# A change to a kernel

A Trainium2 kernel in raw Bass. Each change is traced through the code before it is run; then its result is given, and at the end why.

## The inputs

From the reference program:

~~~python
D_MODEL = 1024
BATCH = 1
SEQ = 256
DEPTH = 2
CTX_LEN = 256
GRID_W = 64
HEAD_DIM = 64
N_GROUPS = 4
GROUP_W = D_MODEL // N_GROUPS
MIX_W = N_GROUPS * GROUP_W
HEADS_PER_GROUP = GROUP_W // HEAD_DIM
CHUNK = 128
DIFF_D = HEAD_DIM // 2
NA_ROWS = 8
NA_COLS = 16
NA_QCOLS = 16
NA_KCOLS = 32
N_EXPERTS = 16
EXPERT_FF = D_MODEL
CAPACITY_FACTOR = 2
ROPE_BASE = 10000.0
EPS = 1e-6
DIFF_Q_BLOCK = 128
A_END = 2 * GROUP_W
B_END = A_END + GROUP_W
C_END = B_END + 3 * GROUP_W
IN_W = C_END + 3 * GROUP_W
N_MIXERS = 2
N_LRU_LAYERS = (DEPTH + 1) // 2
N_POOL_LAYERS = DEPTH // 2
D_FF = 11 * D_MODEL // 4
D_RNN = 5 * D_MODEL // 4
LRU_HEADS = 16
LRU_HEAD_DIM = D_RNN // LRU_HEADS
CONV_WIDTH = 4
LRU_C = 8.0
POOL_WINDOWS = (2, 4, 8, 16)
POOL_GROUPS = len(POOL_WINDOWS)
POOL_GROUP_DIM = D_MODEL // POOL_GROUPS
PLE_DIM = 256
RMS_EPS = 1e-6
_drawn_inputs = setup_inputs
def setup_inputs(seed=0):
    out = dict(first_inputs(seed))
    for name, value in second_inputs(seed + 1).items():
        if name != "x":
            out[name + "_2"] = value
    return out
def setup_inputs(seed=0):
    import zlib
    import numpy as np
    out = dict(_drawn_inputs(seed))
    spreads = {}
    factors = {'norm1_g': 5.895,
     'norm2_g': 5.801,
     'head_out_g': 4.436,
     'sgu_b': 199.858,
     'diff_qn_g': 8.0,
     'diff_kn_g': 8.0,
     'diff_lambda': 3.467,
     'na_qn_g': 8.0,
     'na_kn_g': 8.0,
     'na_rpb': 8.0,
     'lru_conv_b_2': 167.872,
     'lru_b_a_2': 200.0,
     'lru_b_x_2': 200.0,
     'pool_b_2': 56.217,
     'ple_norm_2': 194.432,
     'ffn1_norm_2': 8.0,
     'mix_norm_2': 5.462,
     'lru_w_a_2': 41.592,
     'lru_w_x_2': 23.392,
     'lru_a_param_2': 37.936,
     'pool_scale_2': 6.268,
     'ffn2_norm_2': 8.0,
     'lru_w_in_2': 8.0,
     'lru_conv_w_2': 8.0,
     'lru_w_out_2': 8.0,
     'ple_w_gate_2': 2.841}
    for name, (base, spread) in spreads.items():
        noise = np.random.default_rng([zlib.crc32(name.encode()), seed]).standard_normal(out[name].shape)
        drawn = base * np.exp(spread * noise) if base else spread * noise
        out[name] = jnp.asarray(drawn.astype(out[name].dtype))
    for name, factor in factors.items():
        out[name] = (out[name] * factor).astype(out[name].dtype)
    return out
~~~

## The kernel

This version passes the check below. Parts that the changes do not touch are left out, as marked.

~~~python
from contextlib import ExitStack
import math
import numpy as np
import concourse.bass as bass
from concourse import mybir
F32 = mybir.dt.float32
F32R = mybir.dt.float32r
BF16 = mybir.dt.bfloat16
ALU = mybir.AluOpType
ACT = mybir.ActivationFunctionType
AX = mybir.AxisListType.X
P = 128
# ... lines 13 to 15 left out
LAYERS = 2
POOL_NORM, LAST_NORM = 2 * LAYERS + 4 + 1, 2 * LAYERS + 4 * LAYERS
EPS = 1e-6
HEADS, HEAD = 4, 64
GROUP = HEADS * HEAD
DIFF = HEAD // 2
# ... lines 22 to 24 left out
CAP = 2 * N // EXPERTS
# ... lines 26 to 47 left out
CONST = {"ident": P, "slot_row": CAP, "slot_col": 1, "band_c": P // DIFF, "band_d": P // HEAD, "cos": 4 * DIFF, "sin": 4 * DIFF}
CONST_W = sum(CONST.values())
ATT = {"cs_d": 2 * P, "cos_n": 2 * N, "sin_n": 2 * N, "no_bias": N}
ATT_W = sum(ATT.values())
def columns(parts, name):
    at = 0
    for key, width in parts.items():
        if key == name:
            return slice(at, at + width)
        at += width
    raise KeyError(name)
# ... lines 59 to 68 left out
COUNTS = {
# ... lines 70 to 72 left out
    "qk_turned": 8, "qk_t_act": 4, "qk_t_dve": 4, "sgu_mixed": 1, "sgu_done": 1,
    "fourier_uv": 4, "uv_ready": 4, "fourier_done": 4, "fourier_read": 2,
    "c_bands": 16, "d_bands": 16, "c_scores": 32, "c_max": 32, "c_exp": 32, "c_weights": 16, "c_turned": 16, "c_wt": 16, "c_pv": 16, "c_out": 4,
    "d_scores": 16, "d_max": 16, "d_exp": 16, "d_turned": 16, "d_wt": 16, "d_pv": 16, "d_out": 16,
# ... lines 77 to 85 left out
def before(name, layer):
    return COUNTS[name] * layer
# ... lines 88 to 100 left out
def build(nc, dram, out_t):
    ctx = ExitStack()
    with ctx:
        def sb(name, shape, dt=F32):
            return ctx.enter_context(nc.sbuf_tensor(name, shape, dt))
        sems = {}
        def sem(name):
            if name not in sems:
                sems[name] = ctx.enter_context(nc.semaphore(name))
            return sems[name]
        def large(stack, suffix, dt):
            return [stack.enter_context(nc.sbuf_tensor(name + suffix, shape, dt)) for name, shape in (
# ... lines 113 to 117 left out
        const = sb("const", [P, CONST_W])
# ... lines 119 to 143 left out
        q_band = part(7168, 8192).rearrange("p (b f) -> p b f", b=8)
# ... lines 145 to 148 left out
        qk_t = part(13312, 15360).rearrange("p (b f) -> p b f", b=4)
# ... lines 150 to 161 left out
        def biases(q, h):
            at = rel_bias[:, q, h, :]
            none = 2048 + columns(ATT, "no_bias").start
            return bass.AP(at.tensor, at.offset, [list(at.ap[0]), [none - N * (HEADS * q + h), 2], [1, N]])
        y_sq = att[:, columns(ATT, "cos_n").start:columns(ATT, "sin_n").stop]
# ... lines 167 to 208 left out
        ident = const[:, columns(CONST, "ident")]
        slot_row = const[:, columns(CONST, "slot_row")]
        slot_col = const[:, columns(CONST, "slot_col")]
# ... lines 212 to 217 left out
        Y_PIECES = [(GROUP * i, HEADS, 4 * HEADS * i) for i in range(4)]
# ... lines 219 to 241 left out
        scaled_before = [sum(KT * s for j, (_, s) in enumerate(norms[:i]) if not in_halves(j) and not by_token(j))
# ... lines 243 to 284 left out
        parts_of = [2 if n >= chunk_at["ffn", 0] and f else 1 for n, f in enumerate(halved)]
# ... lines 286 to 297 left out
        for n, floats in enumerate(halved):
# ... lines 299 to 326 left out
        def halve_lead(act, n, j=None):
            for i in range(parts_of[n]) if j is None else (j,):
# ... lines 329 to 331 left out
                act.activation(halves(n)[0][:, at], slot(n)[:, at], ACT.Copy).then_inc(sem("chunk_lead"), 1)
# ... lines 333 to 338 left out
        def units(l):
            return [(q, h) for q in (range(4) if l == 0 else range(2)) for h in range(HEADS)]
        def keys(q):
            return (0, 512) if q < 2 else (256, 256)
        block = ctx.enter_context(nc.Block())
        @block.sync
        def _(sp):
            loaded = sem("setup_loaded")
# ... lines 347 to 349 left out
            sp.dma_start(const[:, :], dram["const"]).then_inc(loaded, 16)
# ... lines 351 to 389 left out
            def load_homes():
                sp.wait_ge(sem("d_pv"), len(units(1)) + before("d_pv", 1))
                for n, i in home_of.items():
# ... lines 393 to 396 left out
                    for j, piece_ in enumerate(HOME_PIECES[i]):
# ... lines 398 to 419 left out
                        load(a + i, "ada_w", SLOT)
                    later_tables()
                else:
                    load(n, "w_in", SLOT)
                for i in range(1, 3):
                    load(n + i, "w_in", SLOT)
                head_tables(l)
                load(n + 3, "w_in", KT * GROUP)
                load(n + 3, "w_in", KT * GROUP, lo=KT * GROUP, first=False)
                load(n + 4, "w_in", KT * GROUP)
                if l == 0:
                    for step in range(1, 5):
                        ada(step)
                for i in range(2):
                    load(chunk_at["w_out", l] + i, "w_out", SLOT)
                if l == 0:
                    for step in range(5, 6):
                        ada(step)
                for e in range(EXPERTS):
                    for c in range(6):
                        if l and e == 0 and c == 3:
                            load_homes()
                        name = ("exp_gate", "exp_up", "exp_down")[c // 2]
                        if expert_chunk(l, e) + c in home_of:
                            read_to[name] += P * SLOT
                        else:
                            load(expert_chunk(l, e) + c, name, SLOT)
                    if l and e == EARLY_PLE:
                        load(chunk_at["ple_proj", 0], "ple_w", 2 * D + 2 * N)
            for l in range(LAYERS):
                ffn(2 * l)
                if l == 0:
                    n = chunk_at["lru", 0]
                    for first, branch in ((n, D_RNN), (n + 5, 0)):
                        for i in range(0, RT, 4):
                            load(first + i // 4, "lru_w", D * min(4, RT - i))
                        if branch:
                            load(n + 3, "lru_w", P * len(PAIRS))
                            load(n + 4, "lru_w", P * len(PAIRS))
                    for i in range(KT // 2):
                        load(n + 8 + i, "lru_w", 2 * RT * P)
                else:
                    load(chunk_at["pool", 0], "pool_w", KT * GROUP + len(POOLS) * WINDOW)
                ffn(2 * l + 1)
                n = chunk_at["ple", l]
                if l:
                    load(chunk_at["ple_proj", l], "ple_w", 2 * D + 2 * N)
                load(n, "ple_w", SLOT)
                load(n + 1, "ple_w", SLOT)
            for lo in (0, KT // 2):
                hi = lo + KT // 2
                sp.wait_ge(sem("norm_scaled"), NORM_END - KT + hi)
# ... lines 472 to 504 stand in the diff
            return part(0, 4096).rearrange("p (k t) -> p k t", k=KT) if i < 4 else \
                part(2560, 4608).rearrange("p (k t) -> p k t", k=KT)
        def norm_pe(pe, release, i):
            width = 2 * N if i == 0 else N
            for lo in range(0, 2 * N, width):
                for k in range(KT):
                    pe.wait_ge(sem("norm_squares"), KT * i + k + 1)
                    mm = pe.matmul(ps[:, 7 if lo else 0, lo:lo + width], mean_w, squares(i)[:, k, lo:lo + width], start=k == 0, stop=k == KT - 1)
                    if k == 0:
                        release(mm)
                mm.then_inc(sem("latent_mean_and_std" if i and lo == 0 else "norm_mean"), 1)
        def norm_mean(pe, release, i):
            pe.wait_ge(sem("square_added"), (KT - 2) * (i - 2 * LAYERS + 1))
            pe.wait_ge(sem("norm_squares"), KT * i + KT)
            out = ps[:, mean_bank(i), 0:N]
            release(pe.matmul(out, mean_w, sq_sum, start=True, stop=False))
            pe.matmul(out, mean_w, squares(i)[:, KT - 1, :], start=False, stop=True).then_inc(sem("norm_mean"), 1)
        def mean_bank(i):
            return 4 if i in (2 * LAYERS + 3, 2 * LAYERS + 7, LAST_NORM) else 0
        def norm_squares(act, i, added):
            width = norms[i][0]
            name, start, tiles = added
            for k in range(KT):
                if k % tiles == 0:
                    act.wait_ge(sem(name), start + k // tiles + 1)
                act.activation(squares(i)[:, k, 0:width], x_res[:, k, 0:width], ACT.Square).then_inc(sem("norm_squares"), 1)
        def norm_act(act, i, rs):
            width = norms[i][0]
            act.wait_ge(sem("norm_mean"), i + 1)
            act.activation(rs[:, 0:width], ps[:, mean_bank(i), 0:width], ACT.Sqrt, bias=eps_col[:, 0:1]).then_inc(sem("norm_std"), 1)
        def norm_act_by_stream(act, i, rs, stream):
            act.wait_ge(*((sem("latent_mean_and_std"), 1) if stream == 0 else (sem("norm_mean"), i + 1)))
            at = slice(N * stream, N * stream + N)
            act.activation(rs[:, at], ps[:, 7 * stream, at], ACT.Sqrt, bias=eps_col[:, 0:1])\
                .then_inc(sem("norm_std" if stream else "latent_mean_and_std"), 1)
        def square(act, i, d):
            act.activation(squares(i)[:, d, :], x_res[:, d, 0:N], ACT.Square).then_inc(sem("norm_squares"), 1)
        def lead(act, d, gain):
            act.activation(h_lead[:, d, :], x_res[:, d, 0:N], ACT.Copy, scale=gain(d)).then_inc(sem("norm_led"), 1)
        def rest(dve, i, d, gain):
            dve.wait_ge(sem("norm_led"), KT * sum(in_halves(j) for j in range(i)) + d + 1)
            dve.scalar_tensor_tensor(h_rest[:, d, :], x_res[:, d, 0:N], gain(d), h_lead[:, d, :],
                                     ALU.mult, ALU.subtract).then_inc(sem("norm_halved"), 1)
        def add_square(dve, i, d, order=range(KT)):
            if d in (0, KT - 1):
                return
            dve.wait_ge(sem("norm_squares"), KT * i + d + 1)
            sums = squares(i)[:, order[0], :] if d == 1 else sq_sum
            dve.tensor_tensor(sq_sum, sums, squares(i)[:, order[d], :], ALU.add).then_inc(sem("square_added"), 1)
            dve.wait_ge(sem("square_added"), (KT - 2) * (i - 2 * LAYERS) + d)
        def norm_gain(name, l):
            g = vec2[:, columns(VEC2, name)]
            return lambda k: g[:, KT * l + k:KT * l + k + 1]
        def head_gain(l):
            return vec1[:, l, columns(VEC1, "head_out_g")]
# ... lines 560 to 570 left out
        def first_lead(act, s, half):
            for k in range(KT // 2 * half, KT // 2 * half + KT // 2):
                act.wait_ge(sem("norm_scaled"), first_order(s, k) + 1)
                act.activation(in_lead[:, k, N * s:N * s + N], in_exact[:, k, N * s:N * s + N], ACT.Copy)\
# ... lines 575 to 597 left out
        def norm_in_dve(dve, link, i, rs, gain, shift):
# ... lines 599 to 606 left out
            for j, (s, k) in enumerate(todo):
# ... lines 608 to 626 left out
        def tokens_of(l, j):
            s, which, a = j // 4, j // 2 % 2, j % 2
            return (which + s) % 2, 2 * s + a, (4, 5, 6, 1, 2, 3, 1, 2)[j]
# ... lines 630 to 649 left out
        @block.tensor
        def _(pe):
# ... lines 652 to 662 left out
            def stay_busy(bank, times):
                one = zeros[:, :]
                four = bass.AP(one.tensor, one.offset, [list(one.ap[0]), [0, 4], list(one.ap[1])])
                for _ in range(times):
# ... lines 667 to 720 left out
            def projection(l):
# ... lines 722 to 728 left out
                def job_product(j, k):
                    c, t, lo, width, _ = jobs[j]
# ... lines 731 to 781 left out
            def fourier_channels(l):
                pe.wait_ge(sem("cs_loaded"), 16 + before("cs_loaded", l))
                tiles = 4 if l == 0 else 2
                pe.wait_ge(sem("qk_t_act"), 2 + before("qk_t_act", l))
                pe.wait_ge(sem("qk_t_dve"), 2 + before("qk_t_dve", l))
                cs = att[:, columns(ATT, "cs_d")]
# ... lines 788 to 792 left out
            def fourier_tokens(l):
# ... lines 794 to 796 left out
                cos_n = att[:, columns(ATT, "cos_n")].rearrange("p (a n) -> p a n", a=2)
                sin_n = att[:, columns(ATT, "sin_n")].rearrange("p (a n) -> p a n", a=2)
                for s in range(2 if l == 0 else 1):
                    if s == 0:
                        pe.wait_ge(sem("sgu_done"), 1 + before("sgu_done", l))
                    for nt in range(2):
                        pe.wait_ge(sem("uv_ready"), 2 * s + 2 + before("uv_ready", l))
                        step = 0
                        for a in range(2):
                            for w, table in enumerate((cos_n, sin_n)):
# ... lines 807 to 819 left out
            def turn_qk(l, which):
                src = (qk_c, qk_d)[which]
                if which == 0:
                    for engine in ("act", "dve"):
                        pe.wait_ge(sem(f"proj_read_{engine}"), sum(j[4] == engine for j in proj_jobs(l)) + before(f"proj_read_{engine}", l))
                pe.wait_ge(sem("qk_ready"), which + 1 + before("qk_ready", l))
                for b in range(4):
# ... lines 827 to 830 left out
                    mm.then_inc(sem("qk_turned"), 1)
            def attention_c(l):
                todo = units(l)
                pe.wait_ge(sem("qk_t_act"), 2 + before("qk_t_act", l))
                pe.wait_ge(sem("qk_t_dve"), 2 + before("qk_t_dve", l))
                def scores(u):
# ... lines 837 to 842 left out
                    pe.wait_ge(sem("c_bands"), u + 1 + before("c_bands", l))
                    for m in range(2):
                        pe.matmul(ps[:, 2 * (u % 3) + m, 0:width], q_band[:, 2 * (u % 4) + m, :],
                                  qk_t[:, 2 + (2 * h + m) // 4, lo:lo + width], start=True, stop=True)\
                            .then_inc(sem("c_scores"), 1)
# ... lines 848 to 851 left out
                for u, (q, h) in enumerate(todo):
# ... lines 853 to 872 left out
            def attention_d(l):
                todo = units(l)
                pe.wait_ge(sem("qk_t_act"), 4 + before("qk_t_act", l))
                pe.wait_ge(sem("qk_t_dve"), 4 + before("qk_t_dve", l))
                def scores(u):
# ... lines 878 to 882 left out
                    pe.wait_ge(sem("d_bands"), u + 1 + before("d_bands", l))
                    pe.matmul(ps[:, u % 3, 0:width], q_band[:, u % 8, :], qk_t[:, 2 + h // 2, lo:lo + width],
                              start=True, stop=True).then_inc(sem("d_scores"), 1)
# ... lines 886 to 895 left out
                for u, (q, h) in enumerate(todo):
# ... lines 897 to 915 left out
            def merge(l):
# ... lines 917 to 920 left out
                for k in range(KT):
# ... lines 922 to 925 left out
                    if k == 4:
                        pe.wait_ge(sem("d_out"), len(units(l)) + before("d_out", l))
# ... lines 928 to 1100 left out
            def experts(l):
# ... lines 1102 to 1104 left out
                for e in range(EXPERTS):
# ... lines 1106 to 1111 left out
                    for which in range(2):
                        for k in range(KT):
                            c = n + 2 * which + k // 4
                            if k % 4 * parts_of[c] % 4 == 0:
                                loaded(pe, c, k % 4 // 2)
                            if k == 0 and which == 0 and e:
                                pe.wait_ge(sem("exp_silu"), e + before("exp_silu", l))
                            if k == 0 and which == 1 and e:
                                pe.wait_ge(sem("exp_hid"), e + before("exp_hid", l))
                            for half in range(2):
                                at = D * (k % 4) + 512 * half
                                mm = expert_product(ps[half * m:half * m + m, which, :], xe[:, k, :], c, at,
# ... lines 1124 to 1126 left out
                        if e == 0 and which < streams:
                            spread_group(l, which)
# ... lines 1129 to 1244 left out
            def lru(norm):
# ... lines 1246 to 1273 left out
                for o in range(RT):
                    mine = [i for i, (a, _) in enumerate(PAIRS) if a == o]
# ... lines 1276 to 1278 left out
                    for which in range(2):
                        for i in mine:
                            mm = pe.matmul(ps[:, 3 + o % 4, N * which:N * which + N],
                                           slot(n + 3 + which)[:, P * i:P * i + P],
# ... lines 1283 to 1374 left out
            pe.wait_ge(sem("setup_loaded"), 16 * 4)
            for l in range(LAYERS):
# ... lines 1377 to 1396 left out
                pe.wait_ge(sem("c_exp"), 2 * len(units(l)) + before("c_exp", l))
# ... lines 1398 to 1416 left out
            for j, d in enumerate(PLE_ORDER):
# ... lines 1418 to 1422 left out
        @block.scalar
        def _(act):
# ... lines 1425 to 1429 left out
            def ada_group(step):
                act.wait_ge(weights_used, chunk_at["ada", step] + 4)
                act.activation(ada_rows, ps[:, 7, :], ACT.Copy).then_inc(sem("ada_rows"), 1)
            def first_ada(half):
                act.wait_ge(weights_used, chunk_at["ada", 0] + 2 * half + 2)
                own = slice(256 * half, 256 * half + 256)
                act.activation(ada_rows[:, own], ps[:, 7, own], ACT.Copy).then_inc(sem("ada_rows"), 1)
            def projection(l, chunks, tiles=range(4)):
                for j, (c, t, lo, width, engine) in enumerate(proj_jobs(l)):
                    if engine != "act" or c not in chunks or t not in tiles:
                        continue
                    act.wait_ge(sem("proj_done"), j + 1 + before("proj_done", l))
                    if c == 2:
                        ins = act.activation(gated[:, t, :], ps[:, j % 6, :], ACT.Gelu_apprx_tanh)
                    elif c < 2:
                        ins = act.activation((qk_c, qk_d)[c][:, t, lo:lo + width], ps[:, j % 6, 0:width], ACT.Copy)
                    else:
                        tokens = 2 * N if l == 0 else N
                        ins = act.activation(fourier_in[:, t, 0:tokens], ps[:, j % 6, 0:tokens], ACT.Copy)
                    ins.then_inc(sem("proj_read_act"), 1)
            def mix_std(lo, hi, width):
                act.activation(mix_ss[:, lo:hi], mix_ss[:, lo:hi], ACT.Sqrt, bias=eps_col[:, 0:1], scale=1.0 / width)\
                    .then_inc(sem("mix_std"), 1)
            def qk_stats(l):
                act.wait_ge(sem("proj_read_act"), 8 + before("proj_read_act", l))
                act.activation(sq_c, qk_c.rearrange("p t f -> p (t f)"), ACT.Square).then_inc(sem("mix_squares"), 1)
                act.wait_ge(sem("mix_sums"), 1 + before("mix_sums", l))
                act.activation(sq_d, qk_d.rearrange("p t f -> p (t f)"), ACT.Square).then_inc(sem("mix_squares"), 1)
                act.wait_ge(sem("mix_sums"), 2 + before("mix_sums", l))
                mix_std(0, 64, DIFF)
                mix_std(64, 96, HEAD)
                halve_lead(act, chunk_at["w_in", l] + 4)
                act.wait_ge(sem("c_normed"), 1 + before("c_normed", l))
                src = qk_c.rearrange("p t f -> p (t f)").rearrange("p (g w e) -> p g w e", w=2, e=8)
                dst = swapped.rearrange("p (g w e) -> p g w e", w=2, e=8)
                for w in range(2):
                    act.activation(dst[:, :, w, :], src[:, :, 1 - w, :], ACT.Copy).then_inc(sem("c_swapped"), 1)
            def gate_stats(l):
                tiles = 4 if l == 0 else 2
                act.wait_ge(sem("proj_read_act"), 8 + tiles + before("proj_read_act", l))
                act.wait_ge(sem("qk_ready"), 1 + before("qk_ready", l))
                act.activation(sq_v[:, 0:GROUP * tiles].rearrange("p (t f) -> p t f", t=tiles),
                               gated[:, 0:tiles, GROUP:2 * GROUP], ACT.Square).then_inc(sem("mix_squares"), 1)
                act.wait_ge(sem("mix_sums"), 3 + before("mix_sums", l))
                mix_std(96, 96 + 4 * tiles, HEAD)
            def read_fourier_uv(l):
                for t in range(4 if l == 0 else 2):
                    act.wait_ge(sem("fourier_uv"), t + 1 + before("fourier_uv", l))
                    if t == 0:
                        act.wait_ge(sem("sgu_done"), 1 + before("sgu_done", l))
                    act.activation(uv_flat[:, t, :], ps[:, t, :], ACT.Copy).then_inc(sem("uv_ready"), 1)
            uv_flat = part(4096, 6144).rearrange("p (t f) -> p t f", t=4)
            def read_qk_t(l, which):
                for b in (0, 2):
# ... lines 1484 to 1489 stand in the diff
                    width = keys(todo[u][0])[1]
                    if u >= 3:
                        act.wait_ge(sem("c_turned"), u - 2 + before("c_turned", l))
                    for m in range(2):
                        i = 2 * u + m
                        act.wait_ge(sem("c_max"), i + 1 + before("c_max", l))
                        act.activation(expo[:, 2 * (u % 3) + m, 0:width], ps[:, 2 * (u % 3) + m, 0:width], ACT.Exp,
                                       bias=c_max[:, i:i + 1], accum_out=c_den[:, i:i + 1]).then_inc(sem("c_exp"), 1)
                act.wait_ge(sem("qk_turned"), 4 + before("qk_turned", l))
                for u in range(3):
                    softmax(u)
                for u, (q, h) in enumerate(todo):
                    width = keys(q)[1]
                    act.wait_ge(sem("c_turned"), u + 1 + before("c_turned", l))
                    if u >= 2:
# ... lines 1505 to 1510 stand in the diff
                todo = units(l)
                def softmax(u):
                    width = keys(todo[u][0])[1]
                    act.wait_ge(sem("d_max"), u + 1 + before("d_max", l))
                    if todo[u][0] < 2:
                        act.activation(expo[:, u % 4, :], expo[:, u % 4, :], ACT.Exp, bias=d_max[:, u:u + 1], scale=-1.0,
                                       accum_out=d_den[:, u:u + 1]).then_inc(sem("d_exp"), 1)
                        return
                    if u >= 4:
                        act.wait_ge(sem("d_turned"), u - 3 + before("d_turned", l))
                    act.activation(expo[:, u % 4, 0:width], ps[:, u % 3, 0:width], ACT.Exp, bias=d_max[:, u:u + 1],
                                   accum_out=d_den[:, u:u + 1]).then_inc(sem("d_exp"), 1)
                softmax(0)
                for u in range(len(todo)):
                    if l == 0 and u in (5, 12):
                        ada_group(3 if u == 5 else 4)
                    if l == 0 and u in (2, 4, 6):
                        y_std(l, u // 2 - 1)
                    if u in (0, 2, 4):
                        y_squares(l, u // 2)
                    if l == 0 and u == len(todo) // 2:
                        halve_lead(act, chunk_at["w_out", l])
                    if u + 1 < len(todo):
                        softmax(u + 1)
                    width = keys(todo[u][0])[1]
                    act.wait_ge(sem("d_turned"), u + 1 + before("d_turned", l))
                    if u >= 2:
# ... lines 1538 to 1543 stand in the diff
                if piece:
                    act.wait_ge(sem("y_sums"), piece + before("y_sums", l))
                if piece == 0:
                    act.wait_ge(sem("sgu_done"), 1 + before("sgu_done", l))
                    act.wait_ge(sem("fourier_read"), tiles // 2 + before("fourier_read", l))
                elif piece == 2:
                    act.wait_ge(sem("c_out"), tiles + before("c_out", l))
                elif piece == 3:
                    act.wait_ge(sem("d_out"), len(units(l)) + before("d_out", l))
                act.activation(y_sq[:, 0:tiles * heads * HEAD].rearrange("p (t f) -> p t f", t=tiles),
                               ycat[:, 0:tiles, lo:lo + heads * HEAD], ACT.Square).then_inc(sem("y_squares"), 1)
            def y_std(l, piece):
                tiles = 4 if l == 0 else 2
                _, heads, at = Y_PIECES[piece]
                act.wait_ge(sem("y_sums"), piece + 1 + before("y_sums", l))
                ss = y_ss[:, at:at + heads * tiles]
                act.activation(ss, ss, ACT.Sqrt, bias=eps_col[:, 0:1], scale=1.0 / HEAD).then_inc(sem("y_std"), 1)
            def lead_of_y(l, tiles_):
                for k in tiles_:
                    act.wait_ge(sem("y_turned"), k + 1 + before("y_turned", l))
                    width = 2 * N if l == 0 else N
                    act.activation(out_lead[:, k, 0:width], ps[:, Y_BANKS[k], 0:width], ACT.Copy,
                                   scale=head_gain(l)[:, k:k + 1]).then_inc(sem("y_t"), 1)
            def route(l):
                tiles = 4 if l == 0 else 2
                act.wait_ge(sem("norm_mean"), 2 * l + 2)
                act.activation(tok_rstd[:, 0:tiles], ps[:, 7, 64:64 + tiles], ACT.Sqrt, bias=eps_col[:, 0:1])\
                    .then_inc(sem("norm_std"), 1)
                act.activation(exp_table, eps_col[:, 0:1], ACT.Exp)
                act.wait_ge(sem("logits_shifted"), 1 + before("logits_shifted", l))
                act.activation(logit[:, 0:EXPERTS * tiles], logit[:, 0:EXPERTS * tiles], ACT.Exp).then_inc(sem("logits_exp"), 1)
                act.wait_ge(sem("tok_rstd"), 1 + before("tok_rstd", l))
                for j in range(2 * tiles):
                    half, t, bank = tokens_of(l, j)
                    act.wait_ge(sem("h_turned"), j + 1 + before("h_turned", l))
                    act.activation(h_tok(l)[:, t, 512 * half:512 * half + 512], ps[:, bank, :], ACT.Copy, scale=tok_rstd[:, t:t + 1])\
                        .then_inc(sem("h_tok_lead"), 1)
                    if j == 5:
                        ada_group(5)
                pick(l, 0)
            def pick(l, half):
                banks = 8 if l == 0 else 4
                for b in range(0, banks, 2):
                    act.wait_ge(sem("gathered"), banks * half + b + 1 + before("gathered", l))
                    out, own = picked_bank(l, b)
                    for k in range(2):
                        col = mod[:, l, 3 * KT + 2 * (b % 4) + k, b // 4:b // 4 + 1]
                        ins = act.activation(out[:, k, :, :], own[:, k, :, :], ACT.Identity, bias=col)
                    ins.then_inc(sem("picked_act"), 1)
            def experts(l):
                m = 2 * CAP if l == 0 else CAP
                streams = m // CAP
                act.wait_ge(sem("spread_rows"), streams + before("spread_rows", l))
                for e in range(EXPERTS):
# ... lines 1598 to 1603 left out
                    if e == 0:
                        for s in range(streams):
                            act.wait_ge(sem("spread"), s + 1 + before("spread", l))
                            act.activation(aff_bc, ps[:, 4:8, 0:N], ACT.Copy).then_inc(sem("aff_copied"), 1)
# ... lines 1608 to 1611 left out
                    act.activation(hid_exp_t[:, 0:8 * m].rearrange("p (b m) -> p b m", b=4), turned, ACT.Copy)\
# ... lines 1613 to 1615 left out
                    for s in range(streams):
                        ins = act.activation((o_lat, o_ctx)[s][32 * j:32 * j + 32, 0:512], ps[32 * s:32 * s + 32, 3, :], ACT.Copy)
                    ins.then_inc(sem("o_read"), 1)
            def ffn_evict(i, c):
# ... lines 1620 to 1623 left out
                act.activation(gates, ps[:, bank:bank + 2, N:2 * N], ACT.Copy).then_inc(sem("ffn_products_rest"), 1)
# ... lines 1625 to 1627 left out
                act.activation(hidden, ps[:, up:up + 2, N:2 * N], ACT.Copy).then_inc(sem("ffn_products_rest"), 1)
# ... lines 1629 to 1631 left out
                act.activation(hid[:, 2 * c:2 * c + 2, 0:N], hidden, ACT.Copy).then_inc(sem("ffn_led"), 1)
# ... lines 1633 to 1636 left out
            def down_rest(i, d):
                if not narrow(i, d):
                    act.wait_ge(sem("ffn_summed"), KT * i + d + 1)
                    act.activation(down_f[:, d % 2, :], ps[:, d, N:2 * N], ACT.Copy).then_inc(sem("ffn_down_rest"), 1)
# ... lines 1641 to 1664 left out
            def lru():
                v = lambda name: vec2[:, columns(VEC2, name)]
# ... lines 1667 to 1681 left out
                for o in range(RT):
                    act.activation(l_a[:, o, :], l_r[:, o, :], ACT.Exp, scale=lru_s[5][:, o:o + 1]).then_inc(sem("lru_a"), 1)
                for o in range(RT):
                    act.activation(l_r[:, o, :], l_r[:, o, :], ACT.Tanh, scale=lru_s[4][:, o:o + 1])\
# ... lines 1686 to 1695 left out
                for o in range(RT):
                    act.wait_ge(sem("lru_out"), o + 1)
                    act.activation(y_lead[:, o, :], l_gate[:, o, :], ACT.Copy).then_inc(sem("lru_led"), 1)
# ... lines 1699 to 1706 left out
            def pool_gains():
                n, gain = chunk_at["pool", 0], norm_gain("mix_norm", 1)
                loaded(act, n)
                for k in range(KT):
                    w = slot(n)[:, GROUP * k:GROUP * k + GROUP]
                    act.activation(w, w, ACT.Copy, scale=gain(k)).then_inc(sem("pool_gained"), 1)
# ... lines 1713 to 1717 left out
            def pooling():
# ... lines 1719 to 1722 left out
                for g in (0, 2):
                    act.wait_ge(sem("pool_mapped"), g + 1)
                    for t in range(2):
                        ins = act.activation(pool_z[:, t, N * g:N * g + N], ps[:, 4 + g, N * t:N * t + N], ACT.Copy,
                                             scale=tok_rstd[:, t:t + 1])
# ... lines 1728 to 1734 left out
            def ple_copies(l):
                for p in range(4):
                    act.wait_ge(sem("ple_proj"), 4 * l + p + 1)
                    act.activation(proj_of(l)[:, 2 * p:2 * p + 2, :], ps[:, 4 + p, :].rearrange("p (d t) -> p d t", d=2), ACT.Copy)\
# ... lines 1739 to 1775 left out
                    act.wait_ge(sem("ple_added"), len(PLE_TILES) * (l + 1))
                    lead(act, 7, gain)
                squares_of(4)
                if following:
                    halve_lead(act, following[1])
            act.wait_ge(sem("setup_loaded"), 16 * 4)
            act.wait_ge(sem("cond_ready"), 1)
            act.activation(cond[:, :, 0:2], cond_in[:, :, :], ACT.Silu).then_inc(sem("cond_ready"), 1)
            act.wait_ge(sem("setup_made"), SETUP["memsets"])
            for l in range(LAYERS):
                if l:
                    act.activation(exp_table, eps_col[:, 0:1], ACT.Sqrt)
                norm_squares(act, 2 * l, ("moe_added", LAST_GROUP + before("moe_added", l - 1), 1) if l else ("setup_loaded", 16 * 4 - 1, KT))
                n, shift = chunk_at["w_in", l], mod[:, l, 0:KT, :]
                if l == 0:
                    act.activation(exp_table, eps_col[:, 0:1], ACT.Sqrt)
                    halve_lead(act, n, 0)
                    norm_act(act, 0, rstd)
                    first_ada(0)
                    first_lead(act, 0, 0)
                    halve_lead(act, n, 1)
                    first_lead(act, 1, 0)
                    first_ada(1)
                    first_lead(act, 0, 1)
                    halve_lead(act, n + 1)
                    first_lead(act, 1, 1)
                    projection(l, (0,))
                    halve_lead(act, n + 2)
                    projection(l, (1,))
                else:
                    norm_act_by_stream(act, 2, rstd, 0)
                    halve_lead(act, n, 1)
                    norm_in_lead(act, 2, shift, (0,), range(2))
                    norm_act_by_stream(act, 2, rstd, 1)
                    norm_in_lead(act, 2, shift, (0,), range(2, KT))
                    halve_lead(act, n + 1)
                    norm_in_lead(act, 2, shift, (1,))
                    projection(l, (0, 1), range(2))
                    halve_lead(act, n + 2)
                    projection(l, (0, 1), range(2, 4))
                halve_lead(act, n + 3)
                if l == 0:
                    act.wait_ge(sem("setup_made"), SETUP["lru_abs"])
                    act.activation(lru_s[1][:, :], lru_s[0][:, :], ACT.Exp, scale=-1.0).then_inc(sem("lam_exp"), 1)
                act.wait_ge(sem("lam_sum"), l + 1)
                act.activation(lam_sum, lam_sum, ACT.Exp).then_inc(sem("lam_exp"), 1)
                qk_stats(l)
                projection(l, (2,))
                gate_stats(l)
                projection(l, (4,))
                read_qk_t(l, 0)
                if l == 0:
# ... lines 1828 to 1836 stand in the diff
                if l:
                    for piece in range(3):
                        y_std(l, piece)
                    y_squares(l, 3)
                    y_std(l, 3)
                    lead_of_y(l, range(KT))
                else:
                    act.activation(exp_table, eps_col[:, 0:1], ACT.Sqrt)
                    y_squares(l, 3)
                    lead_of_y(l, (0, 1))
                    y_std(l, 3)
                    lead_of_y(l, range(2, KT))
                halve_lead(act, chunk_at["w_out", l] + 1)
                norm_squares(act, 2 * l + 1, ("mix_added", before("mix_added", l), 1))
                route(l)
                experts(l)
                if l == 0:
                    halve_lead(act, chunk_at["w_in", 1], 0)
            n, gain, start = chunk_at["ffn", 0], norm_gain("ffn1_norm", 0), LAST_GROUP + before("moe_added", 1)
            halve_lead(act, n, 0)
            for d in range(KT):
                act.wait_ge(sem("moe_added"), start + d + 1)
                lead(act, d, gain)
                if d == 1:
                    halve_lead(act, n, 1)
            for d in range(KT):
                square(act, 2 * LAYERS, d)
            halve_lead(act, n + 1)
            f = [chunk_at["ffn", i] for i in range(2 * LAYERS)]
            ffn(0, 4, norm_gain("mix_norm", 0), (chunk_at["lru", 0], chunk_at["lru", 0] + 1))
            lru()
            ffn(1, 6, norm_gain("ple_norm", 0), (chunk_at["ple", 0], chunk_at["ple", 0] + 1))
            ple(0, 7, norm_gain("ffn1_norm", 1), (f[2], f[2] + 1))
            ffn(2, 8, None, (f[3],))
            pooling()
            ffn(3, 10, norm_gain("ple_norm", 1), (chunk_at["ple_proj", 1], chunk_at["ple", 1]))
            ple(1, 11, None, ())
            norm_act(act, LAST_NORM, rstd2)
        @block.vector
        def _(dve):
            count = [0]
            def link(ins):
                count[0] += 1
                ins.then_inc(sem("dve_chain"), 1)
                dve.wait_ge(sem("dve_chain"), count[0])
            def bc(ap, n):
                return bass.AP(ap.tensor, ap.offset, [list(x) for x in ap.ap] + [[0, n]])
            def bc_mid(ap, n):
                a = [list(x) for x in ap.ap]
                return bass.AP(ap.tensor, ap.offset, a[:-1] + [[0, n]] + a[-1:])
            def ada_group(step):
                l, i = divmod(step, 3)
# ... lines 1889 to 1898 left out
            def first_ada(half):
# ... lines 1900 to 1912 left out
                g = vec1[:, 0, columns(VEC1, "norm1_g")][:, own]
                link(dve.scalar_tensor_tensor(gain1[:, own, :], mod[:, 0, KT + 4 * half:KT + 4 * half + 4, :], 1.0, bc(g, 2),
                                              ALU.add, ALU.mult))
            def gains(l, which):
                dst, at, name = ((gain1, KT, "norm1_g"), (gain2, 4 * KT, "norm2_g"))[which]
                g = vec1[:, l, columns(VEC1, name)]
                link(dve.scalar_tensor_tensor(dst[:, :, :], mod[:, l, at:at + KT, :], 1.0, bc(g, 2), ALU.add, ALU.mult))
            def head_gains(l):
                lam_init = 0.8 - 0.6 * math.exp(-0.3 * l)
                hg = vec1[:, l, columns(VEC1, "head_out_g")][:, 4:6]
                link(dve.tensor_scalar(hg, hg, 1.0 - lam_init, None, ALU.mult))
            def row_constants(l):
                lam_init = 0.8 - 0.6 * math.exp(-0.3 * l)
                dve.wait_ge(sem("rows_loaded"), 32 + before("rows_loaded", l))
                for dst, table, name in ((rope_cos, "cos", "c_gain"), (rope_sin, "sin", "c_gain_swapped")):
                    t = const[:, columns(CONST, table)].rearrange("p (t d) -> p t d", t=4)
                    g = rows[:, columns(ROWS, name)].rearrange("p (w d) -> p w d", w=2)
# ... lines 1930 to 1932 left out
                lam = rows[:, columns(ROWS, "lambda")].rearrange("p (a b d) -> p a b d", a=2, b=2)
# ... lines 1934 to 1940 left out
            def projection(l):
                for j, (c, t, lo, width, engine) in enumerate(proj_jobs(l)):
# ... lines 1943 to 1950 left out
            def qk_norms(l):
# ... lines 1952 to 1955 left out
                for lo, groups, scale in ((0, 8, DIFF ** -0.5), (64, 4, HEAD ** -0.5)):
                    q = mix_ss[:, lo:lo + 8 * groups].rearrange("p (t w g) -> p t w g", t=4, w=2)[:, :, 0, :]
                    link(dve.tensor_scalar(q, q, scale, None, ALU.mult))
# ... lines 1959 to 1973 left out
                g = rows[:, columns(ROWS, "d_gain")].rearrange("p (w d) -> p w d", w=2)
# ... lines 1975 to 1987 left out
            def spatial_gating(l):
# ... lines 1989 to 1991 left out
                b = vec1[:, l, columns(VEC1, "sgu_b")]
# ... lines 1993 to 2003 left out
            def read_qk_t(l, which):
                for b in (1, 3):
                    dve.wait_ge(sem("qk_turned"), 4 * which + b + 1 + before("qk_turned", l))
                    width = 512 if l == 0 or b >= 2 else N
                    dve.tensor_copy(qk_t[:, b, 0:width], ps[:, b, 0:width]).then_inc(sem("qk_t_dve"), 1)
            def attention_c(l):
                todo = units(l)
                def maxima(u):
                    width = keys(todo[u][0])[1]
                    for m in range(2):
                        i = 2 * u + m
                        dve.wait_ge(sem("c_scores"), i + 1 + before("c_scores", l))
# ... lines 2016 to 2036 left out
                for u, (q, h) in enumerate(todo):
# ... lines 2038 to 2044 left out
            def attention_d(l):
                todo = units(l)
                def maximum(u):
                    width = keys(todo[u][0])[1]
                    dve.wait_ge(sem("d_scores"), u + 1 + before("d_scores", l))
# ... lines 2050 to 2084 left out
            def y_sums(l, piece):
                tiles = 4 if l == 0 else 2
                _, heads, at = Y_PIECES[piece]
# ... lines 2088 to 2318 left out
            def softplus_abs():
                a = vec2[:, columns(VEC2, "a_param")]
# ... lines 2321 to 2324 left out
            def softplus_rate():
# ... lines 2326 to 2338 left out
                link(dve.tensor_tensor(pool_bias, vec2[:, columns(VEC2, "pool_b")], vec2[:, columns(VEC2, "pool_scale")], ALU.mult))
            def lru():
                v = lambda name: vec2[:, columns(VEC2, name)]
# ... lines 2342 to 2410 left out
            def pooling():
# ... lines 2412 to 2428 left out
                scale, following = vec2[:, columns(VEC2, "pool_scale")], norm_gain("ffn2_norm", 1)
                for d in range(KT):
# ... lines 2431 to 2434 left out
                    dve.scalar_tensor_tensor(x, ps[:, d // 2, N * (d % 2):N * (d % 2) + N], scale[:, d:d + 1], x,
# ... lines 2436 to 2491 left out
            dve.wait_ge(sem("setup_loaded"), 16 * 4)
# ... lines 2493 to 2581 left out
            final = vec2[:, columns(VEC2, "final_norm")]
# ... lines 2583 to 2590 left out
def host_constants():
    f = np.float32
    tok = np.arange(N)
    const = {
# ... lines 2595 to 2598 left out
    const["band_c"] = np.kron(np.eye(P // DIFF), np.ones((DIFF, 1)))
    const["band_d"] = np.kron(np.eye(P // HEAD), np.ones((HEAD, 1)))
# ... lines 2601 to 2607 left out
    const["cos"] = cos.transpose(1, 0, 2).reshape(P, 4 * DIFF)
    const["sin"] = sin.transpose(1, 0, 2).reshape(P, 4 * DIFF)
    turn = 2 * np.pi * np.outer(tok, tok) / N
    scale = 1.0 / math.sqrt(N * HEAD)
# ... lines 2612 to 2615 left out
    att = {
        "no_bias": np.zeros((P, N)),
        "cos_n": on_partitions(np.cos(turn) * scale),
        "sin_n": on_partitions(-np.sin(turn) * scale),
# ... lines 2620 to 2626 left out
    return {
        "router_sum": np.concatenate([np.eye(EXPERTS, dtype=f), np.zeros((32 - EXPERTS, EXPERTS), f)] * 4),
        "const": packed(const, CONST), "att": packed(att, ATT),
        "expand": np.ascontiguousarray(expand.reshape(64, 512)),
    }
def host_layout(a):
# ... lines 2633 to 2664 left out
    def ffn_pieces(i):
        l, which = divmod(i, 2)
        gate, up, down = (a[f"ffn{which + 1}_w_{w}_2"][l] for w in ("gate", "up", "down"))
# ... lines 2668 to 2736 left out
~~~

## The check

Each version is built for the chip and then run in the instruction-level simulator with its race detector on. The run must end, and the outputs must be finite and agree with the reference within bounds. A version can fail by a data race, a semaphore race, a deadlock, NaN or inf, wrong values, a read of memory that it has not written, or a refusal by the build. The simulator fills memory that was never written with NaN and refuses most reads of bytes that still belong to an earlier tile. The race detector takes semaphore waits and drains, with what follows from them, as order. Queue order serves between TensorE's matmuls and transposes, except in the row-tile case below; on another engine it does not order a compute instruction's write after an earlier compute instruction's read, whatever the distance. It also counts as data races, when nothing orders them, two engines on one PSUM bank and 32-partition quadrant, reads included; two matmuls from different row tiles of one tiling mode into one bank and quadrant; and two Pool instructions in which different Q7 cores both read or both write the same 16 partitions, the cores being counted from each operand's start partition. A wait on an engine's compute instruction covers its earlier compute instructions. Most reads of SBUF or PSUM bytes last written under another tensor's name are refused, padding included.

## Change 1, to the kernel above

~~~diff
--- before.py
+++ after.py
@@ -472,33 +472,6 @@
                 sp.dma_start(out_t[:, N * lo:N * hi].rearrange("p (k t) -> p k t", k=KT // 2), h_buf[:, lo:hi, 0:N])\
                     .then_inc(sem("out_stored"), 16)
             sp.wait_ge(sem("out_stored"), 32)
-        @block.gpsimd
-        def _(pool):
-            for l in range(LAYERS):
-                if l == 0:
-                    pool.wait_ge(sem("setup_loaded"), 16 * 4)
-                pool.wait_ge(sem("qk_t_act"), 1 + before("qk_t_act", l))
-                pool.wait_ge(sem("qk_t_dve"), 1 + before("qk_t_dve", l))
-                band = const[:, columns(CONST, "band_c")]
-                for u, (q, h) in enumerate(units(l)):
-                    if u == 0:
-                        pool.wait_ge(sem("qk_turned"), 4 + before("qk_turned", l))
-                    if u >= 4:
-                        pool.wait_ge(sem("c_scores"), 2 * (u - 3) + before("c_scores", l))
-                    for m in range(2):
-                        g = 2 * h + m
-                        ins = pool.tensor_scalar(q_band[:, 2 * (u % 4) + m, :], qk_t[:, g // 4, P * q:P * q + P],
-                                                 band[:, g % 4:g % 4 + 1], None, ALU.mult)
-                    ins.then_inc(sem("c_bands"), 1)
-                pool.wait_ge(sem("qk_t_act"), 3 + before("qk_t_act", l))
-                pool.wait_ge(sem("qk_t_dve"), 3 + before("qk_t_dve", l))
-                pool.wait_ge(sem("c_scores"), 2 * len(units(l)) + before("c_scores", l))
-                band = const[:, columns(CONST, "band_d")]
-                for u, (q, h) in enumerate(units(l)):
-                    if u >= 8:
-                        pool.wait_ge(sem("d_scores"), u - 7 + before("d_scores", l))
-                    pool.tensor_scalar(q_band[:, u % 8, :], qk_t[:, h // 2, P * q:P * q + P],
-                                       band[:, h % 2:h % 2 + 1], None, ALU.mult).then_inc(sem("d_bands"), 1)
         def squares(i):
             if i == 3:
                 return part(0, 2048).rearrange("p (k t) -> p k t", k=KT)
@@ -1484,6 +1457,32 @@
                     act.wait_ge(sem("qk_turned"), 4 * which + b + 1 + before("qk_turned", l))
                     width = 512 if l == 0 or b >= 2 else N
                     act.activation(qk_t[:, b, 0:width], ps[:, b, 0:width], ACT.Copy).then_inc(sem("qk_t_act"), 1)
+            def c_bands(l, which):
+                band = const[:, columns(CONST, "band_c")]
+                for u in which:
+                    q, h = units(l)[u]
+                    if u == 0:
+                        act.wait_ge(sem("qk_t_act"), 2 + before("qk_t_act", l))
+                        act.wait_ge(sem("qk_t_dve"), 1 + before("qk_t_dve", l))
+                    if u >= 4:
+                        act.wait_ge(sem("c_scores"), 2 * (u - 3) + before("c_scores", l))
+                    for m in range(2):
+                        g = 2 * h + m
+                        ins = act.activation(q_band[:, 2 * (u % 4) + m, :], qk_t[:, g // 4, P * q:P * q + P], ACT.Copy,
+                                             scale=band[:, g % 4:g % 4 + 1])
+                    ins.then_inc(sem("c_bands"), 1)
+            def d_bands(l, which):
+                band = const[:, columns(CONST, "band_d")]
+                for u in which:
+                    q, h = units(l)[u]
+                    if u == 0:
+                        act.wait_ge(sem("qk_t_act"), 4 + before("qk_t_act", l))
+                        act.wait_ge(sem("qk_t_dve"), 3 + before("qk_t_dve", l))
+                        act.wait_ge(sem("c_scores"), 2 * len(units(l)) + before("c_scores", l))
+                    if u >= 8:
+                        act.wait_ge(sem("d_scores"), u - 7 + before("d_scores", l))
+                    act.activation(q_band[:, u % 8, :], qk_t[:, h // 2, P * q:P * q + P], ACT.Copy,
+                                   scale=band[:, h % 2:h % 2 + 1]).then_inc(sem("d_bands"), 1)
             def attention_c(l):
                 todo = units(l)
                 def softmax(u):
@@ -1505,6 +1504,8 @@
                         act.wait_ge(sem("c_pv"), u - 1 + before("c_pv", l))
                     act.activation(w_t[:, u % 2, 0:width // P, :].rearrange("p k f -> p (k f)"), ps[:, 6, 0:width],
                                    ACT.Copy).then_inc(sem("c_wt"), 1)
+                    if u + 4 < len(todo):
+                        c_bands(l, (u + 4,))
                     if u + 3 < len(todo):
                         softmax(u + 3)
             def attention_d(l):
@@ -1538,6 +1539,8 @@
                         act.wait_ge(sem("d_pv"), u - 1 + before("d_pv", l))
                     act.activation(w_t[:, u % 2, 0:width // P, :].rearrange("p k f -> p (k f)"), ps[:, 4 + u % 2, 0:width],
                                    ACT.Copy).then_inc(sem("d_wt"), 1)
+                    if u + 6 < len(todo):
+                        d_bands(l, (u + 6,))
             def y_squares(l, piece):
                 tiles = 4 if l == 0 else 2
                 lo, heads, _ = Y_PIECES[piece]
@@ -1828,9 +1831,11 @@
                     ada_group(1)
                 else:
                     halve_lead(act, chunk_at["w_out", l])
+                c_bands(l, range(4))
                 read_fourier_uv(l)
                 attention_c(l)
                 read_qk_t(l, 1)
+                d_bands(l, range(6))
                 if l == 0:
                     ada_group(2)
                 attention_d(l)
~~~

### Trace

1. The hunks in order.
   - Hunk 1 deletes the whole `@block.gpsimd` program. It wrote `q_band` from `qk_t` and `const`, incremented `c_bands` and `d_bands`, and waited on `setup_loaded`, `qk_t_act`, `qk_t_dve`, `qk_turned`, `c_scores` and `d_scores`.
   - Hunk 2 adds `c_bands` and `d_bands` helpers on the scalar engine, as `ACT.Copy` with a per-partition scale.
   - Hunk 3 issues `c_bands(l, (u + 4,))` in the C loop, before `softmax(u + 3)`.
   - Hunk 4 issues `d_bands(l, (u + 6,))` at the end of each D trip.
   - Hunk 5 places `c_bands(l, range(4))` before `read_fourier_uv`, and `d_bands(l, range(6))` after `read_qk_t(l, 1)`.

2. Are the operands legal? `q_band` and `qk_t` are SBUF views with a 128-element run, and `band[:, g % 4:g % 4 + 1]` is a [P, 1] SBUF column. The Trainium skill, "ScalarE: Activation LUTs", gives scale as an immediate or a [128,1] pointer and lists copy as filler in every table set. The mask values are 0 and 1, so a copy with scale gives the same product as `tensor_scalar` with mult. Bias stays immediate. Values and shapes stand.

3. Are the inputs written before the first read? `const` is loaded by DMA, and the scalar program begins with `act.wait_ge(sem("setup_loaded"), 16 * 4)`, so it is covered.
   - C reads `qk_t[:, g // 4, ...]` with g from 0 to 7, so blocks 0 and 1.
   - The scalar engine writes b = 0, 2 and the vector engine b = 1, 3.
   - `qk_t_act >= 2 + before` covers block 0 on the same engine by completion, and `qk_t_dve >= 1 + before` covers block 1.
   - D waits for 4 and 3. The second pass of block 0 is act count 3 and of block 1 is dve count 3.
   - With counts of 4 per layer, layer 1 waits for 6 and 5, then 8 and 7.
   All reads are covered.

4. Does the semaphore arithmetic hold over `q_band` slots in C? Unit u writes slots 2(u % 4) and 2(u % 4) + 1.
   - u = 0..3 fill slots 0..7 with no score wait.
   - u = 4 waits `c_scores >= 2`, both score products of unit 0.
   - u = 9 waits for 12, units 0..5, and unit 5 owned its slots.
   - u = 15 waits for 24, units 0..11, and unit 11 owned its slots.
   Each write follows the matmul reads by a wait. `c_bands` is incremented once per unit after the second copy, and a wait on an instruction covers its earlier ones. Totals are 16 for layer 0 and 8 for layer 1, as before, so `before("c_bands", 1)` = 16 agrees.

5. Can C deadlock, now that the softmax engine also makes bands?
   - Bands 0..3 are issued first, so scores 0..2 can run and `softmax(0..2)` meet their maxima.
   - At u = 0, after `c_turned >= 1` and the w_t copy, unit 4 waits `c_scores >= 2`, long met. `softmax(3)` needs scores of unit 3, whose band is in the first four.
   - At u = 6, unit 10 waits `c_scores >= 14`. Unit 6's scores came before its softmax, so it is met.
   - At u = 11 unit 15 is made, waiting for 24, and `softmax(14)` follows. At u = 12 no band is made and `softmax(15)` needs only bands through 15.
   PE scores use banks 2(u % 3) + m, so unit u + 3 needs unit u's banks free. Before trip u, bands through u + 3 have been issued. No cycle appears in C.

6. Can D deadlock?
   - `d_bands(l, range(6))` first waits for all `c_scores`, 32 or 16. The attention loop already passed every softmax, so this is met.
   - It waits for dve count 3, produced by the vector engine's `read_qk_t` with `which` = 1 from PE's turned blocks. Neither visible piece needs a later scalar action.
   - At u = 0 unit 6 has no slot wait. At u = 2 unit 8 waits `d_scores >= 1`; at u = 9 unit 15 waits for 8, covering unit 7.
   - `softmax(u + 1)` needs the band of u + 1, at most five ahead of the last issued one. Score banks are u % 3, so PE cannot run far past that.
   - In layer 1 the trips u = 0, 1 make units 6 and 7, eight in all.
   D closes.

7. Do new scalar reads of `qk_t` race with later writes? `read_qk_t(l, 1)` rewrites block 0 on the same queue, which alone is not order. Each band read increments `c_bands`; PE waits on it, scores are read for `c_max`, and every softmax waits on `c_max`. So all C reads are ordered before the rewrite. The vector engine's write of block 1 waits on `qk_turned >= 6`, from PE turns of the second source; the exact PE position is left out, but removing Pool changes only the reader's engine, and the chain still runs through `c_bands`. D reads reach layer 1 through `d_bands`, `d_scores` and `d_max`.

8. Which waits left with the Pool block? The one not carried over is `qk_turned >= 4 + before`. The scalar engine has waited only for `qk_turned` 3 in `read_qk_t(l, 0)`, and dve count 1 implies 2. Could the fourth turn still be reading bytes under `q_band`? That turn reads `qk_c`. `q_band` is floats 7168 to 8192; the address of `qk_c` is in left-out lines. `attention_c` still waits for `qk_turned` 4 before it writes `expo`, so `expo` is a candidate for sharing bytes with `qk_c`. No printed line puts `q_band` there. In layer 0 `ada_group(1)` also stands between; in layer 1 only `halve_lead`. This remains possible but unshown.

9. Does `q_band` clash with other scalar scratch, such as `sq_c`, `sq_d`, `swapped` or `sq_v`? Their reads are closed by `mix_sums` waits, and `qk_turned` follows `qk_ready`, itself after the rope work. In layer 1 the first four writes follow layer 0's D scores through `d_max`. `uv_flat` is 4096 to 6144 and `qk_t` 13312 to 15360, both disjoint from `q_band`.

10. Are there new PSUM accesses? None; bands touch SBUF only. Each band semaphore keeps a single producing engine, so no ambiguous increments arise.

11. The riskiest new access is the first write to `q_band` before the fourth turn is known complete; only the hidden placement of `qk_c` could make that a race, and the printed addresses show no overlap. The slot reuse itself is closed by `act.wait_ge(sem("c_scores"), 2 * (u - 3) + before("c_scores", l))`. The forecast is a pass, with a data race as the remaining risk.

Verdict before the run: it passes the check (chance of passing: 75 in 100).

### Result

The version failed with a data race.

~~~text
RaceCondition: Single-core race (core 0)
WRITE(arena) without proper synchronization with prior op READ(arena) which is PE instruction #2808, but this WRITE is only synchronized with PE instructions through #2805.
Prior Instruction I-4238 :  PE Matmult out=[dt.float32@ps_set+1792:[[4096, 128], [1, 128]]] in=[dt.float32@const_set:[[423, 128], [1, 128]], dt.float32@arena_set+7552:[[16384, 128], [1, 128]]] start_tensor_calc=True stop_tensor_calc=True is_transpose=True tile_size=(128, 128) tile_position=(0, 0) 
Current Instruction I-12854 : ACT Activation out=[dt.float32@arena_set+7552:[[16384, 128], [1, 128]]] in=[dt.float32@arena_set+13312:[[16384, 128], [1, 128]], 0, dt.float32@const_set+164:[[423, 128], [1, 1]], 0] func=ActivationFunctionType.Copy  update:S[c_bands]++1
~~~

## Trying a fix

Step 8 found the missing wait but kept it open. PE #2808 turns `qk_c` from `arena_set+7552` into bank 3; #2805 ends the third turn; the ACT copy writes `q_band` slot 3, also 7552. The repair must supply `qk_turned` 4 before the first band.

~~~diff
--- before.py
+++ after.py
@@ -1463,4 +1463,5 @@
                     q, h = units(l)[u]
                     if u == 0:
+                        act.wait_ge(sem("qk_turned"), 4 + before("qk_turned", l))
                         act.wait_ge(sem("qk_t_act"), 2 + before("qk_t_act", l))
                         act.wait_ge(sem("qk_t_dve"), 1 + before("qk_t_dve", l))
~~~

`qk_turned` 4, or 12 in layer 1, comes after the last turn of `qk_c`, so every band write follows those reads. The fourth turn needs nothing from the bands: `fourier_channels` already waits for `qk_t_dve` 2, which requires it, so a deadlock is unlikely. D starts after all C scores and lost no wait. What remains is an overlap in the left-out arena layout that this race hid. Chance of passing: 90 in 100.

The patched version passed the check.

The run confirms that the added wait cures the race; the patched version was not run on a chip. It adds little order: the first band now waits for the fourth turn, and that overlap is given up. The later `qk_turned` 4 wait in `attention_c` is now redundant; moving it ahead of `c_bands(l, range(4))` would serve too. That #2805 ends the third turn is a guess at the left-out products of a turn.

## Why change 1 failed

The check decides the case: a write must be ordered after another engine's earlier read of the same bytes. Before the change, `pool.wait_ge(sem("qk_turned"), 4 + before("qk_turned", l))` gave Pool that order ahead of its first `q_band` write. The Trainium skill, "Trainium Architecture — The Big Picture", calls unsynchronised access by independent engines a real hazard. A chip could therefore transpose overwritten values; whether its timing would do so was not run.

The trace in hindsight. Step 8 reached the lost wait and then left it: "No printed line puts `q_band` there." It assumed that unprinted placement made the wait dispensable. The printed code already argued otherwise. Pool's `qk_t_act` 1 and `qk_t_dve` 1 covered both blocks that it read for C, and Pool touched no PSUM. Those two waits imply only turns 1 and 2, so what `qk_turned` 4 added was the completion of turns 3 and 4, that is, of their reads of their source, and it stood before the first `q_band` write.

Step 9 checked `sq_c`, `sq_d`, `swapped` and `sq_v` but not `qk_c`, the buffer at issue.

Step 11 repeated the error with "the printed addresses show no overlap". The printed addresses show neither overlap nor its absence.

Step 6 is loose about distance: at `softmax(u + 1)` in trip u, bands through u + 5 are issued as far as there are units, so the needed one is up to four behind the last. Its conclusion is unaffected. The counts in steps 3 and 4 and the slot reuse in steps 4 and 5 recount correctly.

To carry over. When a block moves to another engine, match each deleted wait with an order that the new engine has before the same access, by a wait or an explicit drain of its own or by what follows from its waits and drains, or show that nothing needs that order any more. A wait that the input reads do not need likely guards the bytes being overwritten.
